# A change to a kernel

A Trainium2 kernel in raw Bass. Each change is traced through the code before it is run; then its result is given, and at the end why.

## The inputs

From the reference program:

~~~python
D_MODEL = 1024
BATCH = 1
SEQ = 256
DEPTH = 2
CHUNK = 64
MIX_WIDTH = D_MODEL
RWKV_HEADS = 8
RWKV_HEAD_DIM = 64
RWKV_WIDTH = RWKV_HEADS * RWKV_HEAD_DIM
DECAY_LORA = 64
ICL_LORA = 64
GATE_LORA = 128
RWKV_IN = 3 * RWKV_WIDTH + DECAY_LORA + ICL_LORA + GATE_LORA
RET_HEADS = 4
RET_QK_DIM = 64
RET_V_DIM = 128
RET_QK_WIDTH = RET_HEADS * RET_QK_DIM
RET_V_WIDTH = RET_HEADS * RET_V_DIM
RET_IN = 2 * RET_QK_WIDTH + 2 * RET_V_WIDTH
PROJ_WIDTH = RWKV_IN + RET_IN
D_FF = 2816
ROPE_BASE = 10000.0
NORM_EPS = 1e-6
LN_X_EPS = 64e-5
HEAD_DIM = 64
A_Q_HEADS = 8
A_KV_HEADS = 2
A_GROUP = A_Q_HEADS // A_KV_HEADS
WINDOW = 128
BLOCK = 128
ROPE_THETA = 500000.0
ROPE_DIM = HEAD_DIM // 4
A_WIDTH = A_Q_HEADS * HEAD_DIM
KV_WIDTH = A_KV_HEADS * HEAD_DIM
B_GROUPS = 8
B_GROUP_DIM = 64
B_WIDTH = B_GROUPS * B_GROUP_DIM
CHUNK_2 = 128
EVEN_IN_WIDTH = A_WIDTH + 2 * KV_WIDTH + 2 * B_WIDTH
EVEN_MIX_WIDTH = A_WIDTH + B_WIDTH
POOL_WINDOWS = (2, 4, 8, 16)
MEM_LEN = 256
def setup_inputs(seed=0):
    out = dict(first_inputs(seed))
    for name, value in second_inputs(seed + 1).items():
        if name != "x":
            out[name + "_2"] = value
    return out
def setup_inputs(seed=0):
    import zlib
    import numpy as np
    out = dict(_drawn_inputs(seed))
    spreads = {}
    factors = {'ln_x_b': 2.745,
     'l0_sinks_2': 8.0,
     'l0_sgu_ln_g_2': 2.97,
     'l0_sgu_ln_b_2': 8.0,
     'l1_ln3_b_2': 2.861}
    for name, (base, spread) in spreads.items():
        noise = np.random.default_rng([zlib.crc32(name.encode()), seed]).standard_normal(out[name].shape)
        drawn = base * np.exp(spread * noise) if base else spread * noise
        out[name] = __import__('jax').numpy.asarray(drawn.astype(out[name].dtype))
    for name, factor in factors.items():
        out[name] = (out[name] * factor).astype(out[name].dtype)
    return out
~~~

## The kernel

This version passes the check below. Parts that the changes do not touch are left out, as marked.

~~~python
from contextlib import ExitStack
import numpy as np
import concourse.bass as bass
from concourse import mybir
F32 = mybir.dt.float32
F32R = mybir.dt.float32r
BF16 = mybir.dt.bfloat16
I32 = mybir.dt.int32
ALU = mybir.AluOpType
ACT = mybir.ActivationFunctionType
AX = mybir.AxisListType
ds = bass.ds
P = 128
D = 1024
S = 256
# ... lines 16 to 21 left out
RW = RH * RN
# ... lines 23 to 29 left out
RETH = 4
DECAY = -float(np.exp(-0.5))
GW = 416
STEPS_FFN = FF // P
TURNS_FFN = STEPS_FFN // 2
T_IDENT, T_CUMI, T_CUMX, T_TOT, T_LMASK, T_LEV, T_ROT, T_DIST = 0, 128, 256, 384, 392, 904, 1672, 1800
T_RES = T_DIST
T_DW = 384
T2 = T_DIST + RETH * T_DW
T_SWA, T_TRI, T_INV, T_LT = 0, 384, 512, 520
T2_SMALL = 536
T_POOL = T2 + T2_SMALL
# ... lines 42 to 46 left out
W0 = 448
# ... lines 48 to 67 left out
PAIR_CHUNKS = 12
PC = PAIR_CHUNKS * NP
NSLOT = 3
# ... lines 71 to 77 left out
def tables():
# ... lines 79 to 97 left out
    for h in range(RETH):
        lg = np.log(1.0 - 2.0 ** (-5.0 - h))
        for c0, js, qs in ((0, np.arange(P), np.arange(S)), (S, np.arange(P) + P, np.arange(P) + P)):
            w = np.exp(lg * np.abs(qs[None, :] - js[:, None])) * (js[:, None] // CHUNK <= qs[None, :] // CHUNK) / 8.0
            t[:, T_DIST + h * T_DW + c0:T_DIST + h * T_DW + c0 + len(qs)] = w
    q = np.arange(P)[:, None]
    t[:, T2:T2 + P] = np.where(i <= q, 0.0, -1e30)
    t[:, T2 + P:T2 + 2 * P] = np.where(i > q, 0.0, -1e30)
    t[:, T2 + 2 * P:T2 + 3 * P] = np.where(i <= q, 0.0, -1e30)
    t[:, T2 + T_TRI:T2 + T_TRI + P] = j <= i
    t[:, T2 + T_INV:T2 + T_INV + 8] = (np.float32(500000.0) ** (-(np.arange(8, dtype=np.float32) * 2.0 / 16))).astype(np.float32)
    t[:, T2 + T_LT:T2 + T_LT + 16] = [b < a for a in range(4) for b in range(4)]
    to = np.arange(S)[None, :]
    for g, win in enumerate(POOLS):
        for n in range(NT):
            js = np.arange(P)[:, None] + n * P
            c0 = T_POOL + (g * NT + n) * S
            t[:, c0:c0 + S] = ((js <= to) & (js > to - win)) / np.minimum(to + 1, win) - (js == to)
    r = t[:, T3:]
    r[:, R_IOTA:R_IOTA + P] = i
    r[:, R_BEFORE:R_BEFORE + P] = j < i
    r[:, R_ONE:R_ONE + P] = 1
    r[:, R_KEY:R_KEY + NE] = NE - 1 - np.arange(NE)
    r[:, R_ID:R_ID + NE] = np.arange(NE)
    r[:, R_RANK:R_RANK + NE * NE] = np.arange(NE * NE) // NE
    return t.astype(np.float32)
VEC_LAYER = 63
RSQ = 7
# ... lines 126 to 132 stand in the diff
NORMS = 3 * DEPTH + 1
MASKS = ((0, 0), (1, 0), (0, 1), (1, 1)) + tuple((lev, hf) for lev in range(2, 6) for hf in range(2))
SHIFTS = 5
LAST_TURN = 20
def both_blocks(nc, A, out):
    ctx = ExitStack()
    with ctx:
        def sb(name, shape, dt=F32):
            return ctx.enter_context(nc.sbuf_tensor(name, shape, dt))
        def sem(name):
            return ctx.enter_context(nc.semaphore(name))
        PS = ctx.enter_context(nc.psum_tensor("PS", [P, 8, 512], F32))
        tab = sb("tab", [P, T_RES])
        x = sb("x", [P, NT, D])
        xn_at = nc.sbuf_base
        xn = sb("xn", [P, NT, D])
        xT_at = nc.sbuf_base
        xTh = sb("xTh", [P, KB, S], F32R)
        xTl = sb("xTl", [P, KB, S], F32R)
# ... lines 152 to 156 left out
        whi = sb("whi", [P, 3, 1024], F32R)
# ... lines 158 to 175 left out
        par = sb("par", [P, 5, RW])
        RA_at = nc.sbuf_base
        RA = sb("RA", [P, 5376])
        RB_at = nc.sbuf_base
        RB = sb("RB", [P, 5888])
# ... lines 181 to 195 left out
        ring = [at(f"ring{n}", [P, 1024], F32, offset=o) for n, o in enumerate((
# ... lines 197 to 211 left out
        ident = tab[:, T_IDENT:T_IDENT + P]
        acc = PS[:, 0:4, :].rearrange("p b n -> p (b n)")
        prev = RA[:, 0:3584].rearrange("p (t n) -> p t n", t=NT)
        mu = RA[:, 3584:5376]
# ... lines 216 to 223 left out
        WL = RB[:, 0:512]
        GL = RB[:, 512:1024]
# ... lines 226 to 228 left out
        dist = RB[:, 1536:3072].rearrange("p (h n) -> p h n", h=RETH)
# ... lines 230 to 249 left out
        pf = par[:].rearrange("p a n -> p (a n)")
# ... lines 251 to 275 left out
        rt_tab = tab[:, P:P + T3_WIDTH]
        hTp = tab[:, 1024:1536]
        iota, before, ones = (rt_tab[:, c0:c0 + P] for c0 in (R_IOTA, R_BEFORE, R_ONE))
# ... lines 279 to 319 left out
        used = [sem(f"{m}_used") for m in ("gate", "up", "down")]
# ... lines 321 to 330 left out
        chunk_hi = sem("chunk_hi")
        chunk_lo = sem("chunk_lo")
        chunk_used = sem("chunk_used")
# ... lines 334 to 337 left out
        param_in = sem("param_in")
# ... lines 339 to 454 left out
            def step(ins):
                step.n += 1
                ins.then_inc(signal, 1)
                eng.wait_ge(signal, start + step.n)
            step.n = 0
            return step
        def shift_cols(n):
            return slice(ORDER[n] * GW, min((ORDER[n] + 1) * GW, RWKV_IN))
        block = ctx.enter_context(nc.Block())
        @block.sync
        def _(sp):
            sp.dma_start(ident, A["tables"][:, T_IDENT:T_IDENT + P]).then_inc(start_in, 16)
            sp.dma_start(x[:], A["x"][0].rearrange("(t p) d -> p t d", p=P)).then_inc(start_in, 16)
            def chunk_load(q, n4, src, free=chunk_lo):
                hold(sp, free, 4 * n4 + q % 4 + 1)
                sp.dma_start(chunk_raw(q, src.shape[1], src.shape[2]), src).then_inc(chunk_in[q % 4], 16)
            def step_load(m, turn, j, src):
                hold(sp, lo_done[m], 2 * turn + j + 1)
                dst = raw[:, m, j]
# ... lines 474 to 480 stand in the diff
                        if chunks is not None:
                            hold(sp, chunk_lo, chunks - 3 + j + 4)
                        step_load(0, t0 + g, j, wg[l].rearrange("(k p) f -> p k f", p=P)[:, :, cols])
                        if chunks is not None:
                            hold(sp, chunk_lo, chunks - 1 + j + 4)
                        step_load(1, t0 + g, j, wu[l].rearrange("(k p) f -> p k f", p=P)[:, :, cols])
# ... lines 487 to 493 stand in the diff
                    hold(sp, lo_done[m], steps + CR)
            def chunks_multiplied(chunks):
# ... lines 496 to 511 stand in the diff
                    for c in range(4):
                        chunk_load(c, 10 * l + n, w_in[:, 2 * c:2 * c + 2, cols])
                w_out = A["w_out"][l].rearrange("(k p) n -> p k n", p=P)
                def out_load(i):
                    j, c = OUT_CHUNKS[i]
                    chunk_load(i % 4, 10 * l + 8 + i // 4, w_out[:, 2 * c:2 * c + 2, j * 512:(j + 1) * 512])
                for i in range(4):
                    out_load(i)
                hold(sp, tilde, l + 1)
                sp.dma_start(par[:, 0], A["ln_x_w"][l].partition_broadcast(P)).then_inc(ln_in, 16)
                sp.dma_start(par[:, 1], A["ln_x_b"][l].partition_broadcast(P)).then_inc(ln_in, 16)
                for i in range(4, 8):
                    out_load(i)
                ffn_load(A["ffn2_w_gate"], A["ffn2_w_up"], A["ffn2_w_down"], l, 2 * TURNS_FFN * l + TURNS_FFN, 40 * l + 40)
            sp.dma_start(gain[:, 0], A["final_norm"].partition_broadcast(P)).then_inc(gain_in[0], 16)
            def by_row(w):
                return w.rearrange("(k p) n -> p k n", p=P)
            q = 40 * DEPTH
            unsplit = 0
            last_split = True
            def load2(w, c0, width, split=True):
                nonlocal q, unsplit, last_split
                for c in range(4):
                    if last_split:
                        chunk_load(q, (q - unsplit) // 4, by_row(w)[:, 2 * c:2 * c + 2, c0:c0 + width])
                    else:
                        chunk_load(q, q // 4, by_row(w)[:, 2 * c:2 * c + 2, c0:c0 + width], chunk_used)
                    q += 1
                if not split:
                    unsplit += 4
                last_split = split
            steps_split(4 * STEPS_FFN)
            load2(A["l0_w_in_2"], 0, W0)
            sp.dma_start(mem, A["mem_2"][0].rearrange("(t p) d -> p t d", p=P)).then_inc(pool_in, 16)
            for l in range(DEPTH):
                w = {n: A[f"l{l}_{n}_2"] for n in ("w_in", "w_out", "xq", "xkv", "xo", "e_gate", "e_up", "e_down")}
                if l == 0:
                    for j in range(1, 4):
                        load2(w["w_in"], j * W0, W0)
                    for dst, src in (
                        (pf[:, 0:T2_SMALL], A["tables"][:, T2:T2 + T2_SMALL]),
                        (sinks, A["l0_sinks_2"].partition_broadcast(P)),
                        (rbias, A["router_bias_2"].partition_broadcast(P)),
                        (pscale, A["l1_pool_scale_2"].rearrange("(k p) -> p k", p=P)),
                        (sgb, A["l0_sgu_b_2"].rearrange("g t -> t g")),
                        (rw, by_row(A["router_w_2"])),
                        (sgu_g, A["l0_sgu_ln_g_2"].partition_broadcast(P)),
                        (sgu_bb, A["l0_sgu_ln_b_2"].partition_broadcast(P)),
                        (pos_i, A["positions_2"][0].rearrange("(t p) -> p t", p=P)),
                        (sgw, A["l0_sgu_w_2"].rearrange("g t s -> t g s")),
                        (rt_tab, A["tables"][:, T3:T_ALL]),
                    ):
                        sp.dma_start(dst, src, allow_slow_non_contiguous=True).then_inc(par2_in, 16)
                    for j in range(4):
                        load2(w["xkv"], j * 512, 512, split=False)
                else:
# ... lines 568 to 570 left out
                    sp.dma_start(pool_t.rearrange("p g t n -> p (g t n)"), A["tables"][:, T_POOL:T3]).then_inc(pool_in, 16)
                    for g in range(4):
                        chunk_load(q, (q - unsplit) // 4, A["l1_pool_w_2"][g].rearrange("(c p) d -> p c d", p=P))
# ... lines 574 to 577 left out
                if l == 0:
                    for j in range(4):
                        load2(A["l1_xkv_2"], j * 512, 512)
                chunks_multiplied(q)
                t0 = 4 * TURNS_FFN + ND * TURNS_E * l
# ... lines 583 to 601 left out
                def pair_load(c):
                    p, part, slot = c // PAIR_CHUNKS, c % PAIR_CHUNKS, c % NSLOT
# ... lines 604 to 608 left out
                    elif c:
                        hold(sp, gat_psum, UNITS * (l + 1))
                    for e in range(2):
                        dst = ring[2 * slot + e][:]
                        if part < 8:
                            sp.dma_start(dst.rearrange("p (k f) -> p k f", k=2), half_of("e_up" if part < 4 else "e_gate", at_p[e], part % 4)).then_inc(p_in[slot], 16)
                        else:
                            sp.dma_start(dst, rows_of(at_p[e], part - 8)).then_inc(p_in[slot], 16)
                n = 0
                at_l = [None, None]
                def large_load():
# ... lines 620 to 622 left out
                    elif n < NC - 4:
# ... lines 624 to 666 left out
        def _(pool):
# ... lines 668 to 671 left out
            with pool.Fori(0, DEPTH) as l:
# ... lines 673 to 676 left out
                for t in range(NT):
                    for lev, hf in MASKS:
# ... lines 679 to 685 left out
                        mask = tab[:, T_LEV + lev * P:T_LEV + (lev + 1) * P]
# ... lines 687 to 693 left out
            with pool.Fori(0, 3 * DEPTH) as k:
# ... lines 695 to 697 left out
        def _(act):
# ... lines 699 to 701 left out
                    nc.scalar.activation(dst[:, 2 * b:2 * b + 2, :], PS[:, 4 + b, :], ACT.Copy).then_inc(xT_act, 2)
            def turn_split(r):
                for b in range(4):
                    act.wait_ge(xT_psum, 4 * r + b + 1)
                    nc.scalar.activation(xTh[:, 2 * b:2 * b + 2, :].rearrange("p k s -> p (k s)"), PS[:, 4 + b, :], ACT.Copy).then_inc(xT_act, 1)
            def turn_scaled(r, gains, banks=range(4), at=4):
                for b in banks:
                    act.wait_ge(xT_psum, 4 * r + b + 1)
                    for i in range(2):
                        k = 2 * b + i
                        last = nc.scalar.activation(xTh[:, k, :], PS[:, at + b, i * S:(i + 1) * S], ACT.Copy, scale=gains[:, k:k + 1])
                    last.then_inc(xT_act, 1)
            def squares():
                for t in range(NT):
                    nc.scalar.activation(xn[:, t], x[:, t], ACT.Square, scale=1.0 / 32, accum_out=rs_in[:, t:t + 1]).then_inc(sq_done, 1)
            def split(m, turn, j, slot=None, past=0):
                act.wait_ge(raw_in[m][j], 16 * (turn + past) + 16)
                if slot is None:
                    act.wait_ge(used[m], 2 * turn + j + 1)
# ... lines 721 to 727 stand in the diff
                act.wait_ge(chunk_in[c], 16 * n4 + 16)
                act.wait_ge(chunk_used, 4 * n4 + c + (3 if c % 2 else 1))
                nc.scalar.activation(whi[:, SPLIT_AT[c], 0:2 * width], raw[:, c // 2, c % 2, 0:2 * width], ACT.Copy).then_inc(chunk_hi, 1)
            def step(turn, j, more=True, ffn=False):
# ... lines 732 to 742 stand in the diff
                        step(t0 + g, j, ffn=True)
                step(t0 + TURNS_FFN - 1, 0, ffn=True)
                step(t0 + TURNS_FFN - 1, 1, False, ffn=True)
            def experts(l):
                t0 = 4 * TURNS_FFN + ND * TURNS_E * l
                t_end = t0 + ND * TURNS_E
                n = 0
                def split_e():
                    nonlocal n
                    act.wait_ge(e_raw_in(n), 16 * (t_end + NC // NRAW * l + n // NRAW + 1))
                    if n < 3:
                        act.wait_ge(used[n], 2 * t_end + 1)
                    elif n < NW:
                        act.wait_ge(p_used, PC * (l + 1))
                    else:
                        act.wait_ge(e_used, NC * l + n - NW + 1)
                    nc.scalar.activation(e_w(n)[0], e_raw(n), ACT.Copy).then_inc(e_hi, 1)
                    n += 1
                def silu_e(i):
# ... lines 762 to 774 left out
                for p in range(NP):
                    for s in range(3):
# ... lines 777 to 783 left out
                        if u + 1 < STEPS_D:
                            split(0, turn + j, 1 - j, past=past)
# ... lines 786 to 790 left out
                        if u + 1 < STEPS_D:
                            split(1, turn + j, 1 - j, past=past)
                        else:
                            split_e()
                        act.wait_ge(used[1], 2 * turn + j + 1 + 1)
                        nc.scalar.activation(gs[:, j], PS[:, 4 + j, 0:S], ACT.Silu).then_inc(silu_ready, 1)
                        split(2, turn, j, past=past)
                pair_out(NP - 1)
                for i in range(NL + 1):
                    if i < NL:
                        if i:
# ... lines 802 to 810 left out
                            else:
                                act.wait_ge(e_used, NC * l + gate_end(0))
                                gains(3 * l + 2, A[f"l{l}_ln3_g_2"], A[f"l{l}_ln3_b_2"])
# ... lines 814 to 829 left out
            norms = [A[name][l] for l in range(DEPTH) for name in ("ffn1_norm", "mix_norm", "ffn2_norm")] + [A["final_norm"]]
            for n, g in enumerate(norms):
# ... lines 832 to 838 left out
            with act.Fori(0, DEPTH) as l:
                t0 = 2 * TURNS_FFN * l
# ... lines 841 to 844 left out
                ffn(t0)
                def split_mix(q, width):
                    act.wait_ge(chunk_in[q % 4], 16 * (10 * l + q // 4) + 16)
                    if q == 0:
                        act.wait_ge(used[2], 2 * (t0 + TURNS_FFN))
                    if q == 2:
                        act.wait_ge(used[2], 2 * (t0 + TURNS_FFN) + 1)
                    if q > 2:
                        act.wait_ge(chunk_used, 40 * l + q + 2)
                    nc.scalar.activation(whi[:, MIX_SLOT[q % 3], 0:2 * width], raw[:, q % 4 // 2, q % 2, 0:2 * width], ACT.Copy).then_inc(chunk_hi, 1)
# ... lines 855 to 932 left out
                                split_mix(30 + lev, 512)
                            if t == 0 and hf == 1 and lev == 1:
                                act.wait_ge(ret_oc, l + 1)
                                nc.scalar.activation(sq, xn[:, :, RW:2 * RW], ACT.Square).then_inc(ret_sq, 1)
                    act.wait_ge(gT_psum, 2 * l + t + 1)
                    nc.scalar.activation(tl[:, 3, t], PS[:, 1, :], ACT.Copy).then_inc(gT_ready, 1)
                    for hf in range(2):
                        rows = slice(64 * hf, 64 * hf + 64)
                        act.wait_ge(u_psum, 4 * l + 2 * t + hf + 1)
                        nc.scalar.activation(U[rows], PS[rows, 2, :], ACT.Copy).then_inc(u_ready, 1)
                    if t:
                        turn_out(0)
                    else:
                        copy_turned(1)
                    act.wait_ge(y_psum, 2 * l + t + 1)
                    nc.scalar.activation(xn[:, t, 0:RW], PS[:, 1, :], ACT.Copy).then_inc(y_ready, 1)
                for q in range(35, 38):
                    split_mix(q, 512)
                turn_out(1)
                for q in range(38, 40):
                    split_mix(q, 512)
                for m in range(2):
                    act.wait_ge(chunk_used, 40 * l + 38 + m + 4)
                    split(m, t0 + TURNS_FFN, 0)
                turn_scaled(4 * l + 3, gainT[:, 2 * KB:3 * KB])
                squares()
                ffn(t0 + TURNS_FFN)
                nc.scalar.activation(gainT[:], gainT_all[:, 3 * KB:6 * KB], ACT.Copy).then_inc(gain_turned, 1)
            def gains(k, g, b):
                act.wait_ge(norm_done, k + 1)
                act.dma_start(gain[:, 0], g.partition_broadcast(P)).then_inc(gain_in[0], 16)
                act.dma_start(gain[:, 1], b.partition_broadcast(P)).then_inc(gain_in[1], 16)
            def evac(n, dst, rooted=False):
                act.wait_ge(group_done, n + 1 + CR)
                b = 2 * (n % 2)
                if rooted:
                    for t in range(NT):
                        last = nc.scalar.activation(dst[:, t], PS[:, b + t, 0:dst.shape[2]], ACT.Copy, scale=root[:, t:t + 1])
                    last.then_inc(group_out, 1)
                    return
                nc.scalar.activation(dst, PS[:, b:b + 2, 0:dst.shape[2]] if len(dst.shape) == 3 else PS[:, b:b + 2, :], ACT.Copy)\
                    .then_inc(group_out, 1)
            def evac_turned(n, dst, j):
                act.wait_ge(group_done, n + 1 + CR)
                b = 2 * (n % 2)
                nc.scalar.activation(dst[:, 4 * j:4 * j + 4, :].rearrange("p k s -> p (k s)"), PS[:, b:b + 2, :].rearrange("p b n -> p (b n)"),
                                     ACT.Copy).then_inc(group_out, 1)
            q = 40 * DEPTH
            def split_chunks(count, width=512):
                nonlocal q
# ... lines 983 to 991 stand in the diff
                if l:
                    gains(3 * l, A[f"l{l}_ln1_g_2"], A[f"l{l}_ln1_b_2"])
                n = 20 + 14 * l
                r = 10 if l == 0 else 15
                if l == 0:
                    for j in range(4):
                        split_chunks(4 if j < 3 else 2, W0)
                        if j == 0:
                            act.wait_ge(rs_given, RSQ * DEPTH + 1)
                        evac(n + j, hid[:, :, j * W0:(j + 1) * W0], True)
                        if j == 0:
                            turn_rows(9, memT)
                    gains(3 * l, A[f"l{l}_ln1_g_2"], A[f"l{l}_ln1_b_2"])
                    act.wait_ge(par2_in, 176)
                    nc.scalar.activation(rws[:, :, 0], rw, ACT.Copy).then_inc(rw_split, 1)
                    n += 4
                    act.wait_ge(ang_ready, 1)
                    nc.scalar.activation(red, red, ACT.Sin).then_inc(hid_act, 1)
                    act.wait_ge(group_out, n + CR)
                    nc.scalar.activation(hid[:, :, 768:1792], hid[:, :, 768:1792], ACT.Gelu_apprx_tanh).then_inc(hid_act, 1)
                else:
                    n += 4
                    for j in range(2):
                        split_chunks(4 if j == 0 else 2)
                        evac(n + j, hid1[:, :, j * 512:(j + 1) * 512])
                    n += 2
                if l == 0:
# ... lines 1019 to 1034 left out
                    split_chunks(2)
                    turn_split(r)
                    split_chunks(6)
                else:
                    split_chunks(2, S)
                    turn_split(r)
                    split_chunks(2, S)
                    split_chunks(1)
# ... lines 1043 to 1045 left out
                    split_chunks(7)
# ... lines 1047 to 1049 left out
                split_chunks(2)
                turn_split(r)
                gains(3 * l + 1, A[f"l{l}_ln2_g_2"], A[f"l{l}_ln2_b_2"])
                for j in range(2):
                    split_chunks(4 if j == 0 else 2)
# ... lines 1055 to 1064 left out
                split_chunks(2)
                turn_split(r + 1)
                split_chunks(2)
                if l == 0:
                    nc.scalar.activation(memh[:], memT, ACT.Copy).then_inc(mem_split, 1)
                split_chunks(4)
                if l == 0:
                    split_chunks(2)
                turn_split(r + 2)
                nc.scalar.activation(xrh[:], x[:], ACT.Copy).then_inc(xr_split, 1)
                if l == 0:
                    split_chunks(1)
                act.wait_ge(re_asked, l + 1)
                nc.scalar.activation(lg, lg, ACT.Exp).then_inc(re_ready, 1)
                if l == 0:
                    split_chunks(3)
                    evac_turned(34, kT, 0)
                    split_chunks(4)
                    evac_turned(35, kT, 1)
                    split_chunks(4)
                    evac(36, vM[:, :, 0:512])
                    split_chunks(2)
                    evac(37, vM[:, :, 512:1024])
                first_split(4 * TURNS_FFN + ND * TURNS_E * l, NC // NRAW * l)
# ... lines 1089 to 1099 left out
                if l == 0:
                    act.wait_ge(e_used, NC)
                    split_chunks(2)
                    turn_split(14)
        @block.vector
        def _(dve):
# ... lines 1106 to 1129 left out
                    dve.wait_ge(xT_psum, 4 * r + b + 1)
                    nc.vector.tensor_copy(dst[:, 2 * b:2 * b + 2, :].rearrange("p k s -> p (k s)"), PS[:, 4 + b, :]).then_inc(xT_dve, 2)
            def turn_split(r, between=None):
                for b in range(4):
                    if b == 2 and between:
                        between()
                    dve.wait_ge(xT_act, 4 * r + b + 1)
                    f = slice(2 * b, 2 * b + 2)
                    nc.vector.tensor_tensor(xTl[:, f, :].rearrange("p k s -> p (k s)"), PS[:, 4 + b, :],
                                            xTh[:, f, :].rearrange("p k s -> p (k s)").bitcast(F32), ALU.subtract).then_inc(xT_dve, 1)
            def split_chunk(ns, c, width):
                dve.wait_ge(chunk_hi, 4 * ns + c + 1)
                nc.vector.tensor_tensor(wlo[:, SPLIT_AT[c], 0:2 * width], raw[:, c // 2, c % 2, 0:2 * width],
                                        whi[:, SPLIT_AT[c], 0:2 * width].bitcast(F32), ALU.subtract).then_inc(chunk_lo, 1)
            def split(m, turn, j, slot=None):
                w = m if slot is None else slot
                dve.wait_ge(hi_done[m], 2 * turn + j + 1)
                nc.vector.tensor_tensor(wlo[:, w], raw[:, m, j], whi[:, w].bitcast(F32), ALU.subtract).then_inc(lo_done[m], 1)
            def ffn_step(turn, j, more=True, ahead=False):
# ... lines 1149 to 1154 stand in the diff
                dve.wait_ge(silu_ready, 2 * turn + j + 1)
                nc.vector.tensor_tensor(h32[:, j], gs[:, j], scaled[:, j, S:2 * S], ALU.mult)
# ... lines 1157 to 1163 stand in the diff
                dve.wait_ge(root_spread, n + 1)
                own(nc.vector.tensor_copy(root_row, PS[:, 6, 0:S]))
                ffn_step(t0, 0, ahead=True)
                ffn_step(t0, 1)
                with dve.Fori(1, TURNS_FFN - 1) as g:
                    for j in range(2):
                        ffn_step(t0 + g, j)
                ffn_step(t0 + TURNS_FFN - 1, 0)
                ffn_step(t0 + TURNS_FFN - 1, 1, False)
                dve.wait_ge(tile_done, n + 1)
                for t in range(NT):
                    if t:
                        dve.wait_ge(used[2], 2 * (t0 + TURNS_FFN) + 1)
                    nc.vector.scalar_tensor_tensor(out=x[:, t], in0=acc[:, t * D:(t + 1) * D], scalar=0.5, in1=x[:, t], op0=ALU.mult, op1=ALU.add)\
                        .then_inc(xn_ready, 1)
            def heads(ap):
                return ap.rearrange("p t (h n) -> p t h n", h=RH)
            def per_head(ap):
                return ap.rearrange("p (t h) -> p t h", t=NT).unsqueeze(3).to_broadcast([P, NT, RH, RN])
# ... lines 1183 to 1187 left out
            with dve.Fori(0, DEPTH) as l:
                own = chain(dve, vec, l * VEC_LAYER)
                t0 = 2 * TURNS_FFN * l
                split(0, t0, 0)
                turn_scaled(4 * l, gainT[:, 0:KB])
                split(1, t0, 0)
                ask_root(3 * l)
                ffn(own, t0, 2 * l)
                def split_mix(q, width):
                    dve.wait_ge(chunk_hi, 40 * l + q + 1)
                    w = MIX_SLOT[q % 3]
                    nc.vector.tensor_tensor(wlo[:, w, 0:2 * width], raw[:, q % 4 // 2, q % 2, 0:2 * width],
                                            whi[:, w, 0:2 * width].bitcast(F32), ALU.subtract).then_inc(chunk_lo, 1)
                def shift(n, part):
                    cols = shift_cols(n)
                    pr, pv = proj[:, :, cols], prev[:, :, cols]
                    if part == 0:
                        dve.wait_ge(shift_in[n], 48 * l + 48)
                        if n == 0:
                            dve.wait_ge(param_in, 176 * l + 176)
                            dve.wait_ge(zero_row, l + 1)
                        own(TTop(pv, pv, pr, ALU.subtract))
                    elif part == 1:
                        own(TTop(pv, pv, row(mu[:, cols]), ALU.mult))
# ... lines 1212 to 1221 left out
                for n in range(1, 8):
# ... lines 1223 to 1226 left out
                    if n == 5:
                        dve.wait_ge(lora_out, l + 1)
                        TTop(sw, PS[:, 6:8, :], row(par[:, 0]), ALU.add).then_inc(z_ready, 1)
                        TTop(av, PS[:, 4:6, :], row(par[:, 1]), ALU.add).then_inc(z_ready, 1)
# ... lines 1231 to 1235 left out
                    if n == 6:
                        own(TTop(kk, k_, row(par[:, 2]), ALU.mult))
# ... lines 1238 to 1240 left out
                    if n == 6:
                        pq = proj[:, :, QCOL:VCOL].rearrange("p t (h n) -> p t h n", h=8)
                        cos = tab[:, T_ROT:T_ROT + 64].rearrange("p (t n) -> p t n", t=NT).unsqueeze(2).to_broadcast([P, NT, 8, 32])
                        sin = tab[:, T_ROT + 64:T_ROT + 128].rearrange("p (t n) -> p t n", t=NT).unsqueeze(2).to_broadcast([P, NT, 8, 32])
# ... lines 1245 to 1256 left out
                    if n == 7:
# ... lines 1258 to 1261 left out
                        own(nc.vector.scalar_tensor_tensor(out=av, in0=av, scalar=-1.0, in1=row(par[:, 3]), op0=ALU.add, op1=ALU.mult))
# ... lines 1263 to 1269 left out
                def masked(h):
# ... lines 1271 to 1273 left out
                    TTop(PT[:, h % 2], PS[:, 6 + h % 2, 0:T_DW], dist[:, h], ALU.mult).then_inc(ret_p, 1)
# ... lines 1275 to 1286 left out
                oh = o.rearrange("p t (h n) -> p t h n", h=RETH)
                lmask = tab[:, T_LMASK:T_LMASK + 512]
# ... lines 1289 to 1315 left out
                def head_scale(t):
# ... lines 1317 to 1322 left out
                    own(TTop(y, y, par[:, 0], ALU.mult))
                    own(TTop(y, y, par[:, 1], ALU.add))
# ... lines 1325 to 1327 left out
                def beside(t, lev):
                    if t == 0 and lev == 2:
                        dve.wait_ge(ret_sq, l + 1)
                        own(nc.vector.tensor_reduce(rs_in[:, 0:8], sq.rearrange("p t (h n) -> p (t h) n", h=RETH), AX.X, ALU.add))
                        nc.vector.tensor_scalar(rs_in[:, 0:8], rs_in[:, 0:8], 1.0 / 128, 1e-6, ALU.mult, ALU.add).then_inc(rs_asked, 1)
                    if t == 0 and lev == 3:
                        own(TTop(kk, kk, row(par[:, 4]), ALU.mult))
# ... lines 1335 to 1338 left out
                for t in range(NT):
# ... lines 1340 to 1373 left out
                    if t == 0:
# ... lines 1375 to 1377 left out
                        own(TTop(oh, oh, rs_out[:, 0:8].rearrange("p (t h) -> p t h", t=NT).unsqueeze(3).to_broadcast([P, NT, RETH, 128]), ALU.mult))
# ... lines 1379 to 1406 left out
                for j in range(2):
                    for q in range(37, 39) if j == 0 else range(39, 40):
                        split_mix(q, 512)
                    if j:
                        for m in range(2):
                            split(m, t0 + TURNS_FFN, 0)
# ... lines 1413 to 1419 left out
                ffn(own, t0 + TURNS_FFN, 2 * l + 1)
# ... lines 1421 to 1436 left out
            def split_chunks(count, width=512):
                nonlocal q
                for _ in range(count):
                    split_chunk(q // 4, q % 4, width)
                    q += 1
            def turn_for_group(r, width=512, turned=True):
                if turned:
                    dve.sem_inc(xn_ready, 2)
                split_chunks(1, width)
                turn_split(r, lambda: split_chunks(1, width))
            def residual(n, k):
                split_chunks(4)
# ... lines 1449 to 1459 left out
                split_chunks(2)
# ... lines 1461 to 1474 left out
            def window_attention():
                for j in range(4):
                    split_chunks(4 if j < 3 else 2, W0)
# ... lines 1478 to 1595 left out
            def experts(l):
                t0 = 4 * TURNS_FFN + ND * TURNS_E * l
                t_end = t0 + ND * TURNS_E
                def fill(count):
                    if l == 0:
                        split_chunks(count)
# ... lines 1602 to 1673 left out
                for m in range(2):
                    split(m, t0, 0)
# ... lines 1676 to 1712 left out
                for p in range(NP):
                    for s in range(3):
# ... lines 1715 to 1722 left out
                        if u + 1 < STEPS_D:
                            split(0, turn + j, 1 - j)
                            split(1, turn + j, 1 - j)
# ... lines 1726 to 1729 left out
                        split(2, turn, j)
# ... lines 1731 to 1765 left out
            split_chunks(1, W0)
            own(TTop(twin[0:2 * NE], ident[0:2 * NE, 0:NE], ident[0:2 * NE, NE:2 * NE], ALU.add))
            turn_scaled(8, gainT_all[:, 6 * KB:7 * KB])
            split_chunks(1, W0)
            ask_root(3 * DEPTH)
            for l in range(DEPTH):
# ... lines 1772 to 1778 left out
                else:
                    split_chunks(6)
                    turn_for_group(15, S)
                    split_chunks(2, S)
                    split_chunks(1)
# ... lines 1784 to 1788 left out
                    split_chunks(1)
# ... lines 1790 to 1793 left out
                split_chunks(6)
# ... lines 1795 to 1807 left out
        def _(pe):
            mm = nc.tensor.matmul
            pe.wait_ge(setup, 3)
            for m in range(3):
                pe.sem_inc(used[m], 1)
            pe.sem_inc(chunk_used, 4)
            pe.sem_inc(group_done, CR)
            pe.sem_inc(group_out, CR)
            def keep_busy(rounds, bank=7):
                with pe.Fori(0, rounds):
# ... lines 1818 to 1837 left out
                    last.then_inc(xT_psum, 1)
                if wait:
                    turned(r)
            def turned(r):
                pe.wait_ge(xT_act, 4 * r + 4)
                hold(pe, xT_dve, 4 * r + 4)
            def gate_up_half(turn, j, m, r=None):
                pe.wait_ge(lo_done[m], 2 * turn + j + 1 + CR)
                if m == 0:
                    pe.wait_ge(hT_ready, 2 * turn + j + 1)
                for k in range(KB):
                    if r is not None and m == 0 and k % 2 == 0:
                        pe.wait_ge(xT_dve, 4 * r + k // 2 + 1)
                    out_, ks = PS[:, 4 + j, m * S:(m + 1) * S], slice(k * P, (k + 1) * P)
                    mm(out_, whi[:, m, ks], xTh[:, k, :], start=(k == 0), stop=False)
                    mm(out_, whi[:, m, ks], xTl[:, k, :], start=False, stop=False)
                    last = mm(out_, wlo[:, m, ks], xTh[:, k, :], start=False, stop=(k == KB - 1))
                last.then_inc(used[m], 1)
            def gate_up(turn, j, r=None):
# ... lines 1857 to 1863 stand in the diff
                    ts = slice(t * P, (t + 1) * P)
                    for n in range(2):
                        out_, ns = PS[:, 2 * t + n, :], slice(n * 512, (n + 1) * 512)
                        mm(out_, hTh[:, j, ts], whi[:, slot, ns], start=opens, stop=False, skip_group_check=True)
                        mm(out_, hTh[:, j, ts], wlo[:, slot, ns], start=False, stop=False, skip_group_check=True)
                        last = mm(out_, hTl[:, j, ts], whi[:, slot, ns], start=False, stop=False, skip_group_check=True)
                    if ends and t == 0:
                        last.then_inc(tile_done, 1)
                last.then_inc(used[2], 1)
            def step(turn, j):
                gate_up(turn + j, 1 - j)
                down(turn, j)
            def ffn(t0, r, ask):
                for b in range(4):
                    mm(PS[:, b, :], zero[:, 0:P], zero[:], start=True, stop=False, skip_group_check=True)
                gate_up(t0, 0, r)
                pe.wait_ge(rs_given, ask + 1)
                for t in range(NT):
                    last = mm(PS[:, 6, t * P:(t + 1) * P], root[:, t:t + 1].to_broadcast([P, P]), ident, start=True, stop=True)
                last.then_inc(root_spread, 1)
                with pe.Fori(0, TURNS_FFN - 1) as g:
                    for j in range(2):
                        step(t0 + g, j)
                step(t0 + TURNS_FFN - 1, 0)
                down(t0 + TURNS_FFN - 1, 1, ends=True)
# ... lines 1889 to 1898 left out
            def gather(l):
                for part, end in enumerate(PICKED):
# ... lines 1901 to 1928 left out
                for u in range(UNITS):
# ... lines 1930 to 1934 left out
                    elif u % 2 == 0:
# ... lines 1936 to 1951 left out
            def experts(l):
                t0 = 4 * TURNS_FFN + ND * TURNS_E * l
# ... lines 1954 to 1968 left out
                def down_e(i):
# ... lines 1970 to 1974 left out
                    elif i < NL - 1:
# ... lines 1976 to 2005 left out
                def pair_chunk(p, c):
                    at_c = PAIR_CHUNKS * p + c
                    slot = at_c % NSLOT
                    pe.wait_ge(p_in[slot], 32 * (PC // NSLOT * l + at_c // NSLOT + 1))
# ... lines 2010 to 2013 left out
                    for k in range(2):
                        for e in range(2):
                            rows, cs = slice(HALF * e, HALF * e + HALF), slice(k * 512, (k + 1) * 512)
                            if c < 8:
                                kk_, c0 = 2 * (c % 4) + k, P * (p % 2) + HALF * e
                                last = mm(PS[rows, 6 + c // 4, :], xgp[p // 2][:, kk_, c0:c0 + HALF], ring[2 * slot + e][:, cs], start=(kk_ == 0), stop=(kk_ == KB - 1),
                                          skip_group_check=True)
                            else:
                                c0 = (c - 8) * P + HALF * e
                                last = mm(PS[rows, 6 + k, :], hTp[:, c0:c0 + HALF], ring[2 * slot + e][:, cs], start=(c == 8), stop=(c == 11), skip_group_check=True)
# ... lines 2024 to 2079 left out
            def group_end(n4):
                pe.wait_ge(chunk_used, 4 * n4 + 4 + 4)
                pe.sem_inc(group_done, 1)
            def group(n, n4, ns, slot, width, at=SPLIT_AT, of=(xTh, xTl), r=None, tiles=False):
                pe.wait_ge(group_out, n + 1)
                for c in range(4):
                    pe.wait_ge(chunk_lo, 4 * ns + c + 1 + 4)
                    if r is not None:
                        pe.wait_ge(xT_dve, 4 * r + c + 1)
                    for t in range(NT):
                        if tiles and c == 3 and t:
                            last.then_inc(tile_done, 1)
                        for i in range(2):
                            out_, k, ts, ws = PS[:, 2 * slot + t, 0:width], 2 * c + i, slice(t * P, (t + 1) * P), slice(i * width, (i + 1) * width)
# ... lines 2094 to 2096 left out
                    last.then_inc(chunk_used, 1)
                group_end(n4)
            def mix_at(n):
                return tuple(MIX_SLOT[(4 * n + c) % 3] for c in range(4))
# ... lines 2101 to 2103 left out
            with pe.Fori(0, DEPTH) as l:
                turn_x(4 * l)
                pe.wait_ge(gain_turned, l + 1)
                ffn(2 * TURNS_FFN * l, 4 * l, RSQ * l)
                turn_x(4 * l + 1)
                warm(3, 0)
                for n in range(8):
# ... lines 2111 to 2118 left out
                    if n == 4:
                        pe.wait_ge(lT_ready, l + 1)
                        pe.wait_ge(param_in, 176 * l + 176)
                        for t in range(NT):
                            ts = slice(t * P, (t + 1) * P)
                            mm(PS[:, 6 + t, :], lT[0:64, 0, ts], WL[0:64], start=True, stop=True)
                            last = mm(PS[:, 4 + t, :], lT[64:128, 0, ts], WL[64:128], start=True, stop=True)
                        last.then_inc(lora_out, 1)
                    if n == 5:
                        pe.wait_ge(z_ready, 2 * l + 2)
                        for t in range(NT):
                            last = mm(PS[:, 6 + t, :], lT[:, 1, t * P:(t + 1) * P], GL, start=True, stop=True)
                        last.then_inc(gate_psum, 1)
                        pe.wait_ge(sig_ready, 2 * l + 1)
                        for t in range(NT):
                            last = mm(PS[:, 4 + t, :], tab[:, T_CUMI:T_CUMI + P], sw[:, t], start=True, stop=True)
                        last.then_inc(cumi_psum, 1)
                    if n == 6:
                        pe.wait_ge(g_ready, l + 1)
                        for t in range(NT):
                            mm(PS[:, 6 + t, :], tab[:, T_CUMX:T_CUMX + P], sw[:, t], start=True, stop=True)
                        pe.wait_ge(exp_ready, 2 * l + 1)
                        for t in range(NT):
                            for q in range(4):
                                c0 = (4 * t + q) * 2
                                last = mm(PS[:, 4, c0:c0 + 2], sw[:, t, q * P:(q + 1) * P], tab[:, T_TOT:T_TOT + 2], start=True, stop=True)
# ... lines 2145 to 2198 left out
                for t in range(NT):
# ... lines 2200 to 2254 left out
                    for hf in range(2):
# ... lines 2256 to 2265 left out
                        elif ch == 1:
                            turn_queries(1)
                        elif ch:
# ... lines 2269 to 2299 left out
                for i, (j, c) in enumerate(OUT_CHUNKS):
# ... lines 2301 to 2305 left out
                    w = MIX_SLOT[(32 + i) % 3]
# ... lines 2307 to 2312 left out
                    last.then_inc(chunk_used, 1)
                    if i == 5 or i == 7:
                        pe.wait_ge(chunk_used, 40 * l + 32 + i + 1 + 4)
                        pe.sem_inc(group_done, 1)
                turn_x(4 * l + 3, True)
                ffn(2 * TURNS_FFN * l + TURNS_FFN, 4 * l + 3, RSQ * l + 6)
# ... lines 2319 to 2324 left out
            def memory_values(n):
                nonlocal n4
                slot = n % 2
                pe.wait_ge(group_out, n + 1)
                for c in range(4):
                    pe.wait_ge(chunk_in[c], 16 * n4 + 16)
                    w = chunk_raw(c, 2, 512)
                    for t in range(NT):
                        for i in range(2):
                            last = mm(PS[:, 2 * slot + t, :], memT[:, 2 * c + i, t * P:(t + 1) * P], w[:, i, :],
                                      start=(c == 0 and i == 0), stop=(c == 3 and i == 1))
                    last.then_inc(chunk_used, 1)
                group_end(n4)
                n4 += 1
            def group_turned(n, split, of=(xTh, xTl), r=None):
                nonlocal n4, ns
                slot = n % 2
                pe.wait_ge(group_out, n + 1)
                for c in range(4):
                    if r is not None:
                        pe.wait_ge(xT_dve, 4 * r + c + 1)
                    if split:
# ... lines 2347 to 2350 left out
                    for f in range(4):
                        out_ = PS[:, 2 * slot + f // 2, (f % 2) * S:(f % 2 + 1) * S]
                        for i in range(2):
                            k, ws = 2 * c + i, slice(i * 512 + f * P, i * 512 + (f + 1) * P)
                            opens, closes = k == 0 and f % 2 == 0, k == KB - 1
                            if split:
# ... lines 2357 to 2361 left out
                    last.then_inc(chunk_used, 1)
                group_end(n4)
                n4 += 1
                ns += split
            turn_x(8)
            warm(3, 0)
            for l in range(DEPTH):
                n = 20 if l == 0 else 38
                for j in range(4 if l == 0 else 2):
                    group2(n + j, W0 if l == 0 else 512, r=(8, 14)[l] if j == 0 else None)
# ... lines 2372 to 2428 left out
                else:
# ... lines 2430 to 2438 left out
                    for j in range(2):
                        pe.wait_ge(group_out, n + 1)
                        for g in range(2):
# ... lines 2442 to 2448 left out
                            last.then_inc(chunk_used, 1)
                        pe.wait_ge(chunk_used, 4 * n4 + 2 * j + 2 + 4)
# ... lines 2451 to 2519 left out
_INS = ["x", "ffn1_norm", "ffn1_w_gate", "ffn1_w_up", "ffn1_w_down", "mix_norm", "w_in", "shift_mu", "w0", "w_lora_up",
        "a0", "a_lora_up", "g_lora_up", "k_k", "k_a", "r_k", "ln_x_w", "ln_x_b", "w_out", "ffn2_norm", "ffn2_w_gate",
# ... lines 2522 to 2527 left out
def kernel(**inputs):
# ... lines 2529 to 2532 left out
    for name in _INS + ["tables"]:
        a = tables() if name == "tables" else np.ascontiguousarray(inputs[name])
# ... lines 2535 to 2540 left out
~~~

## The check

Each version is built for the chip and then run in the instruction-level simulator with its race detector on. The run must end, and the outputs must be finite and agree with the reference within bounds. A version can fail by a data race, a semaphore race, a deadlock, NaN or inf, wrong values, a read of memory that it has not written, or a refusal by the build. The simulator fills memory that was never written with NaN and refuses most reads of bytes that still belong to an earlier tile.

## Change 1, to the kernel above

~~~diff
--- before.py
+++ after.py
@@ -126,7 +126,7 @@
 SPLIT_AT = (0, 1, 2, 1)
 CR = 2
 ORDER = (3, 4, 1, 2, 0, 5, 6, 7)
-MIX_SLOT = (2, 0, 1)
+MIX_SLOT = (2, 1, 0)
 OUT_CHUNKS = ((0, 2), (0, 3), (1, 2), (1, 3), (0, 0), (0, 1), (1, 0), (1, 1))
 OUT_BANK = (2, 6)
 TURN_OUT = (2, 3, 0, 1)
@@ -474,7 +474,7 @@
                 if m < 2:
                     dst = dst.rearrange("p (k f) -> p k f", k=KB)
                 sp.dma_start(dst, src).then_inc(raw_in[m][j], 16)
-            def ffn_load(wg, wu, wd, l, t0, chunks=None):
+            def ffn_load(wg, wu, wd, l, t0, chunks=None, between=None):
                 def turn_load(g, chunks=None):
                     for j in range(2):
                         cols = ds((2 * g + j) * P, P)
@@ -487,7 +487,11 @@
                         step_load(2, t0 + g, j, wd[l, cols, :])
                 if chunks is not None:
                     turn_load(0, chunks)
-                with sp.Fori(0 if chunks is None else 1, TURNS_FFN) as g:
+                if between is not None:
+                    with sp.Fori(0, 4) as g:
+                        turn_load(g)
+                    between()
+                with sp.Fori(4 if chunks is None else 1, TURNS_FFN) as g:
                     turn_load(g)
             def steps_split(steps):
                 for m in range(2):
@@ -496,16 +500,17 @@
                 hold(sp, chunk_used, chunks + 4)
             with sp.Fori(0, DEPTH) as l:
                 w_in = A["w_in"][l].rearrange("(k p) n -> p k n", p=P)
-                ffn_load(A["ffn1_w_gate"], A["ffn1_w_up"], A["ffn1_w_down"], l, 2 * TURNS_FFN * l)
-                sp.dma_start(mu, A["shift_mu"][l].partition_broadcast(P)).then_inc(param_in, 16)
-                sp.dma_start(tab[:, P:T_RES], A["tables"][:, P:T_RES]).then_inc(param_in, 16)
-                for n, name in enumerate(("w0", "a0", "k_k", "k_a")):
-                    sp.dma_start(par[:, n], A[name][l].partition_broadcast(P)).then_inc(param_in, 16)
-                sp.dma_start(par[:, 4], A["r_k"][l].rearrange("h n -> (h n)").partition_broadcast(P)).then_inc(param_in, 16)
-                sp.dma_start(WL[0:64], A["w_lora_up"][l]).then_inc(param_in, 16)
-                sp.dma_start(WL[64:128], A["a_lora_up"][l]).then_inc(param_in, 16)
-                sp.dma_start(GL, A["g_lora_up"][l]).then_inc(param_in, 16)
-                sp.dma_start(dist, A["tables"][:, T_DIST:T2].rearrange("p (h n) -> p h n", h=RETH)).then_inc(param_in, 16)
+                def mix_params():
+                    sp.dma_start(mu, A["shift_mu"][l].partition_broadcast(P)).then_inc(param_in, 16)
+                    sp.dma_start(tab[:, P:T_RES], A["tables"][:, P:T_RES]).then_inc(param_in, 16)
+                    for n, name in enumerate(("w0", "a0", "k_k", "k_a")):
+                        sp.dma_start(par[:, n], A[name][l].partition_broadcast(P)).then_inc(param_in, 16)
+                    sp.dma_start(par[:, 4], A["r_k"][l].rearrange("h n -> (h n)").partition_broadcast(P)).then_inc(param_in, 16)
+                    sp.dma_start(WL[0:64], A["w_lora_up"][l]).then_inc(param_in, 16)
+                    sp.dma_start(WL[64:128], A["a_lora_up"][l]).then_inc(param_in, 16)
+                    sp.dma_start(GL, A["g_lora_up"][l]).then_inc(param_in, 16)
+                    sp.dma_start(dist, A["tables"][:, T_DIST:T2].rearrange("p (h n) -> p h n", h=RETH)).then_inc(param_in, 16)
+                ffn_load(A["ffn1_w_gate"], A["ffn1_w_up"], A["ffn1_w_down"], l, 2 * TURNS_FFN * l, between=mix_params)
                 steps_split(2 * STEPS_FFN * l + STEPS_FFN)
                 for n in range(8):
                     cols = slice(ORDER[n] * GW, (ORDER[n] + 1) * GW)
@@ -721,7 +726,7 @@
                 nc.scalar.activation(whi[:, m if slot is None else slot], raw[:, m, j], ACT.Copy).then_inc(hi_done[m], 1)
             def first_split(turn, past=0):
                 for m in range(2):
-                    if m == 1:
+                    if m == 0:
                         act.wait_ge(used[2], 2 * turn + 1)
                     split(m, turn, 0, past=past)
             def split_chunk(n4, c, width):
@@ -732,11 +737,15 @@
                 if more:
                     for m in range(2):
                         split(m, turn + j, 1 - j)
+                elif ffn:
+                    act.wait_ge(used[0], 2 * turn + j + 1 + 1)
+                    split(2, turn, j, 0)
                 act.wait_ge(used[1], 2 * turn + j + 1 + 1)
                 if ffn:
                     act.wait_ge(gu_scaled, 2 * turn + j + 1)
                 nc.scalar.activation(gs[:, j], scaled[:, j, 0:S] if ffn else PS[:, 4 + j, 0:S], ACT.Silu).then_inc(silu_ready, 1)
-                split(2, turn, j, 1 if ffn and not more else None)
+                if more or not ffn:
+                    split(2, turn, j)
             def ffn(t0):
                 with act.Fori(0, TURNS_FFN - 1) as g:
                     for j in range(2):
@@ -983,9 +992,8 @@
                 for _ in range(count):
                     split_chunk(q // 4, q % 4, width)
                     q += 1
-            split_chunks(1, W0)
             act.wait_ge(used[2], 8 * TURNS_FFN + 1)
-            split_chunks(1, W0)
+            split_chunks(2, W0)
             turn_scaled(8, gainT_all[:, 6 * KB:7 * KB])
             squares()
             for l in range(DEPTH):
@@ -1149,6 +1157,8 @@
                 if more and not ahead:
                     for m in range(2):
                         split(m, turn + j, 1 - j)
+                if not more:
+                    split(2, turn, j, 0)
                 dve.wait_ge(used[1], 2 * turn + j + 2)
                 nc.vector.tensor_tensor(scaled[:, j].rearrange("p (m s) -> p m s", m=2), PS[:, 4 + j, :].rearrange("p (m s) -> p m s", m=2),
                                         root_row.unsqueeze(1).to_broadcast([P, 2, S]), ALU.mult).then_inc(gu_scaled, 1)
@@ -1157,7 +1167,8 @@
                 nc.vector.tensor_tensor(hTh[:, j], gs[:, j], scaled[:, j, S:2 * S], ALU.mult).then_inc(h_ready, 1)
                 dve.wait_ge(h_ready, 2 * turn + j + 1)
                 nc.vector.tensor_tensor(hTl[:, j], h32[:, j], hTh[:, j].bitcast(F32), ALU.subtract).then_inc(hT_ready, 1)
-                split(2, turn, j, None if more else 1)
+                if more:
+                    split(2, turn, j)
             def ffn(own, t0, n):
                 for m in range(2):
                     split(m, t0, 1)
@@ -1857,7 +1868,7 @@
                 for m in range(2):
                     gate_up_half(turn, j, m, r)
             def down(turn, j, opens=False, ends=False):
-                slot = 1 if ends else 2
+                slot = 0 if ends else 2
                 pe.wait_ge(lo_done[2], 2 * turn + j + 1 + CR)
                 pe.wait_ge(hT_ready, 2 * turn + j + 1 + CR)
                 for t in range(NT):
~~~

### Trace

1. The hunks in order.
 - `MIX_SLOT` goes from (2, 0, 1) to (2, 1, 0): the whi/wlo slot of each mix chunk q%3.
 - `ffn_load` gains `between`: a loop 0..3, the callback, then a loop from 4.
 - `mix_params` wraps eleven param_in DMAs (mu, tab, par, WL, GL, dist) and moves them into the first FFN.
 - `first_split`: the used[2] wait moves from m==1 to m==0.
 - ACT `step`: the last FFN step splits the down weights into slot 0, before the Silu, after a used[0] wait.
 - ACT's opening of the second part: both chunk splits come after the used[2] wait.
 - DVE `ffn_step`: the last down split moves early and to slot 0.
 - PE `down`: `slot = 0 if ends`.

2. `ffn_load` trips. With `between`, turns 0..3 load, then 4..TURNS_FFN-1, so each turn loads once. With chunks=40l+40, turn 0 is loaded by `turn_load(0, chunks)` and the loop starts at 1. Both calls are covered.

3. `mix_params` count: mu 1, tab 1, four names 4, r_k 1, two WL halves 2, GL 1, dist 1, which is 11 × 16 = 176. Readers wait for `176 * l + 176`, which matches. Could layer 1's early DMAs overwrite layer 0's tables still in use? Before them, `hold(sp, lo_done[m], 2 * turn + j + 1)` passed for turn t0+3. With the CR=2 offset this means step 2(t0+2)+1 of layer 1's first FFN is split, so the previous mixing phase is over. FFN temporaries in those ranges would have met these DMAs in the old placement also, since its last steps were still running then. The start-up uses of RA, RB and tab are in lines left out; nothing printed shows a conflict.

4. Last FFN step, s = 2*turn+1. ACT runs `act.wait_ge(used[0], 2 * turn + j + 1 + 1)`, i.e. s+2. used[0] starts at 1 and rises once per gate half, so s+2 means the gate half of step s has finished reading whi[0] and wlo[0]. ACT then writes whi[0] and raises hi_done[2]. DVE waits for hi_done[2] at s+1 and writes wlo[0], ordered behind the same gate read. PE's `down(..., ends=True)` reads slot 0 after lo_done[2]. All three agree.

5. Does the early split deadlock? The gate half of s needs hT_ready at s+1, which with CR means step s-2, and lo_done[0] of s, which DVE gave in its step s-1. Neither needs DVE's step s. raw_in[2][1] needs lo_done[2] of s-2. There is no cycle.

6. Start of the mix, with s = 2(t0+TURNS_FFN)-1. q=0 goes to slot 2 and waits for used[2] at 2(t0+TURNS_FFN), so the down of s-1, the last reader of slot 2, is done. q=1 goes to slot 1, last read by the up half of s; ACT already waited for used[1] at s+2 before the last Silu. q=2 goes to slot 0 and waits for used[2] at one more, which is the final down in slot 0. For q=3, chunk_used at 40l+5, less the 4 preset, is one chunk used: chunk 0, same slot 2. A middle trip, q=20: 22-4 = 18 used, chunks 0..17, and slot 0 was last chunk 17. These hold.

7. End of the mix, where slots return to FFN weights. Chunk 37: 37%3=1, slot 1. Chunk 38: 38%3=2, slot 0. Chunk 39: slot 2. PE uses `w = MIX_SLOT[(32 + i) % 3]`; i=6 gives chunk 38, slot 0. After the split of chunk 39, ACT runs:
 `act.wait_ge(chunk_used, 40 * l + 38 + m + 4)` and `split(m, t0 + TURNS_FFN, 0)`.
 For m=0 in layer 0 the wait is 42, less 4 preset, 38 chunks used: 0..37. ACT then overwrites whi[0], where chunk 38 lies. For m=1 the wait is 43, chunk 38 used, guarding slot 1, which holds only chunk 37. In the old order chunk 37 had slot 0 and 38 had slot 1, so these waits fitted; the diff leaves them untouched.

8. Is there another wait that closes it? Inside `split`, `used[0]` at 2*turn+1 counts gate halves, all of the first FFN, and is already met. raw_in[0][0] comes from SP after `hold(sp, chunk_lo, chunks - 3 + j + 4)`: 40l+41, i.e. 37 chunks split, so chunk 36 has left raw[0][0]. That says nothing of chunk 38. `split_mix(39)` waited only for 41, chunk 36 used. ACT's turn_scaled and squares come later. So nothing orders the ACT write of whi[0] after PE's chunk 38 matmuls, nor after DVE's `raw - whi` of chunk 38.

9. DVE side: `split_mix(39)` precedes `split(0, ...)`, whose hi_done[0] wait carries ACT's chunk 37 knowledge only. Its wlo[0] write is likewise unordered with PE's reads of chunk 38. The Trainium skill's overview says engines run in parallel and synchronize only through semaphores, so program position on another engine gives no cover. Chunk 37's completion is exactly when PE turns to chunk 38, so the overlap is likely in time as well.

10. `first_split`: the wait now precedes the slot 0 write and guards the final down of the previous FFN, which sits in slot 0; m=1 follows it on ACT. The second part's opening waits for used[2] at 8*TURNS_FFN+1 before slot 0 is written, the final down's count. The PE down does not depend on those chunk splits, so no hang.

11. Weighing: the early parameter loads and the slot 0 down are ordered by printed lines. The end-of-mix handover is one chunk short for slot 0, in both layers. The forecast is a data race on whi slot 0 (and wlo slot 0) between ACT's first gate split of the second FFN and the chunk 38 reads by PE and DVE; wrong values would be its consequence, met later.

Verdict before the run: it fails with a data race (chance of passing: 4 in 100).

### Result

The version failed with a data race.

~~~text
RaceCondition: Single-core race (core 0)
WRITE(whi) without proper synchronization with prior op READ(whi) which is DVE instruction #366, but this WRITE is only synchronized with DVE instructions through #365.
Prior Instruction I-6315 : DVE TensorTensor wait:S[chunk_hi]>=R[DVE_tmp_6312] out=[dt.float32r@wlo_set:[[3072, 128], [1, 1024]]] in=[dt.float32@raw_set+2048:[[6144, 128], [1, 1024]], dt.float32@whi_set:[[3072, 128], [1, 1024]]] op=AluOpType.subtract  update:S[chunk_lo]++1
Current Instruction I-3838 : ACT Activation wait:S[gate_used]>=R[Activation_tmp_3320] out=[dt.float32r@whi_set:[[3072, 128], [1, 1024]]] in=[dt.float32@raw_set:[[6144, 128], [1, 1024]], 0, 1, 0] func=ActivationFunctionType.Copy  update:S[gate_hi]++1
~~~

## Trying a fix

Step 7 found it. The message's DVE #366 reads `raw_set+2048` (q%4=2) and `whi_set` slot 0: chunk 38. The unordered WRITE is ACT's `gate_hi` split. The m=0 wait must count 39 used chunks plus the 4 preset; m=1 already reaches 43.

~~~diff
--- before.py
+++ after.py
@@ -962,5 +962,5 @@
                     split_mix(q, 512)
                 for m in range(2):
-                    act.wait_ge(chunk_used, 40 * l + 38 + m + 4)
+                    act.wait_ge(chunk_used, 40 * l + 39 + 4)
                     split(m, t0 + TURNS_FFN, 0)
                 turn_scaled(4 * l + 3, gainT[:, 2 * KB:3 * KB])
~~~

At 40*l+43 PE has used chunk 38, which it starts only after DVE's `chunk_lo` for it, so both readers of slot 0 precede the new write. DVE's `wlo[0]` write follows through `gate_hi`. The m=1 split already needed 43 before later work on ACT and DVE, so no new cycle appears. The main risk is a conflict of the early parameter DMAs in unprinted lines that this race hid. Chance of passing: 85 in 100.

The patched version passed the check.

The pass confirms the count of 39 chunks for slot 0; the patched version was not run on a chip. The patch cures the fault. That PE starts chunk 38 only after DVE's `chunk_lo` rests on left-out lines. Slot 1 is free one chunk earlier than its wait says. No run tested the early parameter loads alone.

## Why change 1 failed

The rule is in the code: a write that reuses a slot must be ordered after the last readers of that slot, and here, of the waits that stand before the `whi[0]` write, only the `chunk_used` wait can do that. Before the change, chunk 37 was the last in slot 0 and chunk 38 the last in slot 1, so the rising count in `40 * l + 38 + m + 4` protected both. A chip would likely be harmed, since the overview page of the Trainium skill has engines ordered only by semaphores, and PE may still read chunk 38 while ACT overwrites it (not run).

The trace in hindsight. The forecast was right. Step 7 decided it, with chunk 38 in slot 0 and 42 less 4 giving only chunks 0 to 37. Steps 8 and 9 closed the other possible orderings and named DVE's `raw - whi` read, the pair in the message. The recounts of steps 4, 6 and 8 hold: s+2, chunk 17 for q=20, and 37 chunks split. Step 3's view of early table use rested partly on left-out lines. The patched version passes with the early parameter loads, the slot 0 down and the moved waits all kept, so the checker finds no fault in them together. The PE pairs on whi[0] and wlo[0] are not named by the message.

To carry over. When a slot rotation is permuted, recompute at each handover to another user which chunk last occupied every slot, and check that the handover wait's count, less its preset, includes that chunk, or that another wait orders that chunk's readers before the new write.
